# A change to a kernel

A Trainium2 kernel in raw Bass. Each change is traced through the code before it is run; then its result is given, and at the end why.

## The inputs

From the reference program:

~~~python
D_MODEL = 1024
BATCH = 1
SEQ = 1024
DEPTH = 1
DEC_BATCH = 8
DEC_SEQ = 16
PAST_LEN = 512
CHUNK = 64
N_META = 16
HEAD_DIM = 64
FOX_HEADS = 8
SWA_HEADS = 8
SWA_KV_HEADS = 2
WINDOW = 128
WINDOW_CHUNKS = WINDOW // CHUNK
SWA_BUF = min(WINDOW, PAST_LEN)
D_FF = 4 * D_MODEL
ROPE_THETA = 10000.0
Q_BLOCK = 128
EPS = 1e-6
FORGET_BIAS_INIT = 3.0
FOX_W = FOX_HEADS * HEAD_DIM
SWA_QW = SWA_HEADS * HEAD_DIM
SWA_KVW = SWA_KV_HEADS * HEAD_DIM
IN_SIZES = (FOX_W, FOX_W, FOX_W, FOX_HEADS, SWA_QW, SWA_KVW, SWA_KVW, D_MODEL, D_MODEL)
D_IN = sum(IN_SIZES)
kernel_name = "fox_swa_sink_meta_streaming_encoder_step"
_drawn_inputs = setup_inputs
def setup_inputs(seed: int = 0) -> dict:
    key = jax.random.key(seed)
    ks = jax.random.split(key, 20)
    nrm = lambda k, shape, scale: jax.random.normal(k, shape, jnp.float32) * scale
    return {
        'x_prompt': nrm(ks[0], (BATCH, SEQ, D_MODEL), 1.0),
        'x_sample': nrm(ks[1], (DEC_BATCH, DEC_SEQ, D_MODEL), 1.0),
        'cache_fox_k': nrm(ks[2], (DEPTH, DEC_BATCH, PAST_LEN, FOX_HEADS, HEAD_DIM), 1.0),
        'cache_fox_v': nrm(ks[3], (DEPTH, DEC_BATCH, PAST_LEN, FOX_HEADS, HEAD_DIM), 1.0),
        'cache_fox_logf': jax.nn.log_sigmoid(FORGET_BIAS_INIT + nrm(ks[4], (DEPTH, DEC_BATCH, PAST_LEN, FOX_HEADS), 1.0)),
        'cache_swa_k': nrm(ks[5], (DEPTH, DEC_BATCH, SWA_BUF, SWA_KV_HEADS, HEAD_DIM), 1.0),
        'cache_swa_v': nrm(ks[6], (DEPTH, DEC_BATCH, SWA_BUF, SWA_KV_HEADS, HEAD_DIM), 1.0),
        'meta_tokens': nrm(ks[7], (N_META, D_MODEL), 1.0),
        'w_in': nrm(ks[8], (DEPTH, D_MODEL, D_IN), D_MODEL ** -0.5),
        'b_forget': FORGET_BIAS_INIT + nrm(ks[9], (DEPTH, FOX_HEADS), 0.1),
        'attn_sinks': nrm(ks[10], (DEPTH, SWA_HEADS), 0.5),
        'w_o_fox': nrm(ks[11], (DEPTH, FOX_W, D_MODEL), FOX_W ** -0.5),
        'w_o_swa': nrm(ks[12], (DEPTH, SWA_QW, D_MODEL), SWA_QW ** -0.5),
        'w_out': nrm(ks[13], (DEPTH, D_MODEL, D_MODEL), D_MODEL ** -0.5),
        'g_pre_mix': 1.0 + nrm(ks[14], (DEPTH, D_MODEL), 0.05),
        'g_post_mix': 1.0 + nrm(ks[15], (DEPTH, D_MODEL), 0.05),
        'g_pre_mlp': 1.0 + nrm(ks[16], (DEPTH, D_MODEL), 0.05),
        'g_post_mlp': 1.0 + nrm(ks[17], (DEPTH, D_MODEL), 0.05),
        'w_up': nrm(ks[18], (DEPTH, D_MODEL, D_FF), D_MODEL ** -0.5),
        'w_down': nrm(ks[19], (DEPTH, D_FF, D_MODEL), D_FF ** -0.5),
    }
def setup_inputs(seed=0):
    import zlib
    import numpy as np
    out = dict(_drawn_inputs(seed))
    spreads = {}
    factors = {'attn_sinks': 8.0}
    for name, (base, spread) in spreads.items():
        noise = np.random.default_rng([zlib.crc32(name.encode()), seed]).standard_normal(out[name].shape)
        drawn = base * np.exp(spread * noise) if base else spread * noise
        out[name] = __import__('jax').numpy.asarray(drawn.astype(out[name].dtype))
    for name, factor in factors.items():
        out[name] = (out[name] * factor).astype(out[name].dtype)
    return out
~~~

## The kernel

This version passes the check below. Parts that the changes do not touch are left out, as marked.

~~~python
from contextlib import ExitStack
import concourse.bass as bass
from concourse import mybir
P = 128
F32 = mybir.dt.float32
F32R = mybir.dt.float32r
ALU = mybir.AluOpType
ACT = mybir.ActivationFunctionType
AX_X = mybir.AxisListType.X
D = 1024
KT = D // P
META, SEQ, STREAMS, NEW = 16, 1024, 8, 16
# ... lines 13 to 19 left out
HEADS, DH = 8, 64
# ... lines 21 to 38 left out
MB = META + P
# ... lines 40 to 43 left out
ITEMS = 64
# ... lines 45 to 66 left out
FOX_FILL = [4, 5] * 32 + [8] * 3
FOX_FILL_UNITS = list(range(4, 17))
SWA_FILL = [6] * 2 + [3] * 56 + [1] * 6 + [2] * 3
SWA_FILL_UNITS = list(range(19, 27))
# ... lines 71 to 77 left out
FOX_ENDS, SWA_ENDS = ends(FOX_FILL, FOX_FILL_UNITS), ends(SWA_FILL, SWA_FILL_UNITS)
SWA_HI = [[(m + 2, x) for e in range(STEPS) for m, c in SWA_ENDS[e] if c == 2 for x in range(2)
           if min(e + 1 + x, STEPS - 1) == s] for s in range(STEPS)]
FOX_CH = [sum(len(fox_chunks(m % 8)) for m in range(n)) for n in range(ITEMS + 1)]
SWA_CB = FOX_CH[ITEMS]
SAM_CB = SWA_CB + ITEMS
# ... lines 84 to 116 left out
def layer(nc, I, O, scratch):
    o_scr, sig_scr, h_scr = scratch
    keep = ExitStack()
    with keep:
        def sb(name, shape, dt=F32, ctx=keep):
            return ctx.enter_context(nc.sbuf_tensor(name, shape, dt))
        def sem(name):
            return keep.enter_context(nc.semaphore(name))
# ... lines 125 to 171 left out
        kk = [sb(f"kk{s}", [P, 8 * MB], F32R, A2) for s in range(2)]
        qs = [sb(f"qs{s}", [P, 1024], F32R, A2) for s in range(2)]
# ... lines 174 to 240 left out
        Uh = sb("Uh", [P, GRP * TOK], F32R, B3)
        Ul = sb("Ul", [P, GRP * TOK], F32R, B3)
        yacc = sb("yacc", [P, TT * D], ctx=B3)
        dh = sb("dh", [P, GRP * D], F32R, B3)
        dl = sb("dl", [P, GRP * D], F32R, B3)
        B3.close()
        Mk.close()
        E1 = ExitStack()
        hend = sb("hend", [P, TT * D], ctx=E1)
        gend = sb("gend", [P, D], ctx=E1)
        jend = sb("jend", [P, D], ctx=E1)
        E1.close()
        Xh3 = Xh[:, :].rearrange("p (k n) -> p k n", k=KT)
        Xl3 = Xl[:, :].rearrange("p (k n) -> p k n", k=KT)
        Mh3 = Mh[:, :].rearrange("p (k n) -> p k n", k=KT)
        Ml3 = Ml[:, :].rearrange("p (k n) -> p k n", k=KT)
        Oh3 = Oh[:, :].rearrange("p (k n) -> p k n", k=KT)
        Ol3 = Ol[:, :].rearrange("p (k n) -> p k n", k=KT)
        raw_full = [sem(f"raw_full{s}") for s in range(2)]
        w_hi, w_lo, w_part, w_half = sem("w_hi"), sem("w_lo"), sem("w_part"), sem("w_half")
        gemm_done = sem("gemm_done")
        bank_free = [sem(f"bank_free{c}") for c in range(3)]
        tp_full = sem("tp_full")
        tp_free = [sem(f"tp_free{s}") for s in range(2)]
        tp_hi = sem("tp_hi")
        sc_full, sc_free = sem("sc_full"), sem("sc_free")
        cst_in, cst_r, id_in, gpre_in = sem("cst_in"), sem("cst_r"), sem("id_in"), sem("gpre_in")
        x_in = [sem(f"x_in{t}") for t in range(10)]
        g_in, ssq_done, rstd_done, x_chain = sem("g_in"), sem("ssq_done"), sem("rstd_done"), sem("x_chain")
        sq_done, xs_done, x_hi, x_lo = sem("sq_done"), sem("xs_done"), sem("x_hi"), sem("x_lo")
        lf_chain, lf_act, lf_done, cum_out = sem("lf_chain"), sem("lf_act"), sem("lf_done"), sem("cum_out")
# ... lines 272 to 277 stand in the diff
        pv_done, o_half, o_done = sem("pv_done"), sem("o_half"), sem("o_done")
        o_out = [sem(f"o_out{x}") for x in range(2)]
        sink_set = sem("sink_set")
        sig_done, sig_out = sem("sig_done"), sem("sig_out")
        rope_sh, rope_mv, rope_a, rope_b = sem("rope_sh"), sem("rope_mv"), sem("rope_a"), sem("rope_b")
        vb_kept, qb_kept, kb_out = sem("vb_kept"), sem("qb_kept"), sem("kb_out")
        k_in, v_in = [sem(f"k_in{e}") for e in range(2)], [sem(f"v_in{e}") for e in range(2)]
        sam_free, s_stage, s_cs, s_red = sem("sam_free"), sem("s_stage"), sem("s_cs"), sem("s_red")
        s_exp, s_sum, s_ob, s_ot = sem("s_exp"), sem("s_sum"), sem("s_ob"), sem("s_ot")
        sg_in = [sem(f"sg_in{e}") for e in range(2)]
        o_hi, o_lo, m_sum, m_hi, m_lo = sem("o_hi"), sem("o_lo"), sem("m_sum"), sem("m_hi"), sem("m_lo")
        wo_hi, wo_lo = sem("wo_hi"), [sem(f"wo_lo{e}") for e in range(2)]
        raw3_full, wo_moved = sem("raw3_full"), sem("wo_moved")
        g2_in, g3_in, rv_done = sem("g2_in"), sem("g3_in"), sem("rv_done")
        xr_in = [sem(f"xr_in{e}") for e in range(2)]
        dn_full, dn_free = sem("dn_full"), sem("dn_free")
        hT_full, hT_free, h_hi = sem("hT_full"), [sem(f"hT_free{e}") for e in range(2)], sem("h_hi")
        h_done, hn_done, sq_a, sq_b = sem("h_done"), sem("hn_done"), sem("sq_a"), sem("sq_b")
        h_out = [sem(f"h_out{e}") for e in range(2)]
        u_hi, u_sq, u_lo, d_hi, d_lo = sem("u_hi"), sem("u_sq"), sem("u_lo"), sem("d_hi"), sem("d_lo")
        yn_done, y_done, y_out = sem("yn_done"), [sem(f"y_done{e}") for e in range(2)], sem("y_out")
        def cols_of(w, c0, reg=None, step=0):
            v = w.rearrange("(k p) n -> p k n", p=P)
            cs_ = bass.ds(reg * step + c0, P) if step else slice(c0, c0 + P)
            return [(lambda d: d[:, 0:4, :], v[:, 0:4, cs_]), (lambda d: d[:, 4:8, :], v[:, 4:8, cs_])]
        def cols_qb(reg):
            v = I["w_in"].rearrange("(k p) n -> p k n", p=P)
            return [(lambda d, g=g: d[:, :, g * DH:(g + 1) * DH],
                     v[:, :, bass.ds(reg * DH + (COL_QB + g * 4 * DH), DH)]) for g in range(2)]
        def cols_gate(g0, reg=None, step=0):
            return cols_of(I["w_in"], COL_GA + g0 * P, reg, step * P)
# ... lines 309 to 314 left out
        def hi(act, U, used=None):
            act.wait_ge(raw_full[U.slot], U.nth * 32 + 32)
            if not isinstance(U.n, int) or U.n >= 2:
                act.wait_ge(gemm_done, U.n * 3 - 3 if used is None else used)
# ... lines 319 to 325 left out
        def lo(pool, U):
            pool.wait_ge(w_hi, U.n + 1)
            for x in range(4):
                q = slice(256 * x, 256 * x + 256)
                nc.gpsimd.tensor_tensor(wl[U.slot][:, q], raw[U.slot][:, q], wh[U.slot][:, q].bitcast(F32),
                                        ALU.subtract).then_inc(w_lo if x == 3 else w_part, 1)
        def gemm(pe, U, c, cols, between=()):
# ... lines 333 to 337 left out
            for k in range(KT):
                ws = slice(k * P, (k + 1) * P)
# ... lines 340 to 353 left out
        def four(bank):
            return bank[:, :].rearrange("p (j n) -> p j n", j=4)
# ... lines 356 to 534 left out
        def ckb_load(sp, H):
            if H >= 2:
                sp.wait_ge(sc_free, FOX_CH[8 * H - 8])
            sp.wait_ge(cum_out, 16)
            sp.dma_start(ckb[H % 2][:, :], cum_rows[H:H + 1, 0:KEYS].to_broadcast([P, KEYS])).then_inc(ckb_in[H % 2], 16)
# ... lines 540 to 559 left out
        def fill_pe(pe, fill, units, s, a, b):
            first = sum(fill[:s])
            for n in range(first + a, first + b):
# ... lines 563 to 569 left out
                ws = slice(k * P, (k + 1) * P)
# ... lines 571 to 642 left out
            sp.wait_ge(rope_b, m)
            for h in range(4):
                o = h ^ 1
                sp.dma_start(sh[32 * h:32 * h + 32, 0:b - a], sh0[32 * o:32 * o + 32, 0:b - a]).then_inc(rope_mv, 16)
        def rope_dve(v, U, c, m, scale, dst):
            a, b = CHUNK_ALL[c]
            v.wait_ge(rope_sh, m * 4 + 4 if m < 6 else 24 + m - 5)
            nc.vector.scalar_tensor_tensor(dst[:, a:b], gb[c][:, 0:b - a], scale, nB[:, a:b],
                                           ALU.mult, ALU.mult).then_inc(bank_free[c], 1)
        def rope_pool(pool, U, c, m, dst):
            a, b = CHUNK_ALL[c]
            if m < 6:
                pool.wait_ge(rope_sh, m * 4 + 4)
            else:
                pool.wait_ge(rope_mv, 64 * (m - 5))
            nc.gpsimd.tensor_tensor(sh[:, 0:b - a], sh[:, 0:b - a], nC[:, a:b], ALU.mult).then_inc(rope_a, 1)
            pool.wait_ge(rope_a, m + 1)
            pool.wait_ge(bank_free[c], U.n + 1)
            nc.gpsimd.tensor_tensor(dst[:, a:b], dst[:, a:b], sh[:, 0:b - a], ALU.add).then_inc(rope_b, 1)
        def q_split_act(act, M, y):
            p, h, c0 = M // 4, M % 4 // 2, META + 512 * (M % 2)
            if M >= 2 and y == 0:
                act.wait_ge(sc_full, FOX_CH[4 * M - 4])
            if y == 0:
                unit_kept(act, u_q(p))
            x = DH * (h ^ y)
            nc.scalar.activation(qs[M % 2][x:x + DH, 0:512], nA[p % 2][DH * h:DH * h + DH, c0:c0 + 512],
                                 ACT.Copy).then_inc(q_hi, 1)
        def q_split_dve(v, M):
            p, h, c0 = M // 4, M % 4 // 2, META + 512 * (M % 2)
            hp = slice(DH * h, DH * h + DH)
# ... lines 674 to 679 stand in the diff
                act.wait_ge(sc_full, FOX_CH[8 * H - 8])
            unit_kept(act, u_k(H // 2))
            nc.scalar.activation(kk[H % 2][hp, 0:KEYS], nB[hp, 0:KEYS], ACT.Copy).then_inc(k_hi, 1)
        def k_split_dve(v, H):
            hp = slice(DH * (H % 2), DH * (H % 2) + DH)
            lp = slice(DH - DH * (H % 2), P - DH * (H % 2))
            v.wait_ge(k_hi, H + 1)
            nc.vector.tensor_tensor(kk[H % 2][lp, 0:KEYS], nB[hp, 0:KEYS], kk[H % 2][hp, 0:KEYS].bitcast(F32),
                                    ALU.subtract).then_inc(k_lo, 1)
        Vs4 = Vs[:, :].rearrange("p (h b x) -> p h b x", h=2, b=9)
        PTh3 = PTh[:, :].rearrange("p (b x) -> p b x", b=9)
        PTl3 = PTl[:, :].rearrange("p (b x) -> p b x", b=9)
        def heads_of(bank, a, b):
            return bank[:, P * a:P * b].rearrange("p (b h x) -> p h b x", b=b - a, h=2)
        def fox_at(n):
            return n // 8, n % 8
        def fox_scores_pe(pe, n, between=None):
            H, i = fox_at(n)
            w, M = fox_w(i), n // 4
# ... lines 699 to 714 stand in the diff
                last.then_inc(sc_full, 1)
        def fox_max_dve(v, n):
            H, i = fox_at(n)
            us, ms, parts = u[n % 2], 3 * (n % 4), fox_chunks(i)
            if n >= 2:
                v.wait_ge(tp_full, TURN[n - 2][-1] + 1)
            if i == 0:
                v.wait_ge(ckb_in[H % 2], 16 * (H // 2) + 16)
            for j, (a, b) in enumerate(parts):
                C = Count(FOX_CH[n] + j)
                v.wait_ge(sc_full, C.n + 1)
                if j:
                    v.wait_ge(sc_free, C.n)
                least = mx[:, ms + j - 1:ms + j] if j else 3e38
                nc.vector.tensor_tensor_reduce(us[:, a:b], sc[C.slot][:, 0:b - a], ckb[H % 2][:, a:b], 1.0, least,
                                               ALU.add, ALU.min, mx[:, ms + j:ms + j + 1]).then_inc(sc_free, 1)
        def fox_exp_act(act, n):
            us, m = u[n % 2][:, 0:fox_w(n % 8)], 3 * (n % 4) + len(fox_chunks(n % 8)) - 1
            act.wait_ge(sc_free, FOX_CH[n + 1])
            nc.scalar.activation(us, us, ACT.Exp, bias=mx[:, m:m + 1], scale=-1.0,
                                 accum_out=ssum[:, n % 4:n % 4 + 1]).then_inc(p_done, 1)
        def inv_dve(v, n):
            v.wait_ge(p_done, n + 1)
            nc.vector.reciprocal(rinv[:, n % 4:n % 4 + 1], ssum[:, n % 4:n % 4 + 1]).then_inc(sum_inv, 1)
        def scale_act(act, n, w):
            us = u[n % 2][:, 0:w]
            act.wait_ge(sum_inv, n + 1)
            nc.scalar.activation(us, us, ACT.Copy, scale=rinv[:, n % 4:n % 4 + 1]).then_inc(p_scaled, 1)
        def fox_tail_pool(pool, n):
            i = n % 8
            if n >= 2:
# ... lines 746 to 770 left out
        def fox_values_pe(pe, G):
            H, e = G // 4, G % 4
# ... lines 773 to 778 left out
            for j in range(2 * e + 3):
                x = P if j == 2 * e + 2 else 0
                vs = Vs4[:, H % 2, j, :]
# ... lines 782 to 789 left out
        def fox_out_dve(v, G):
            H, e = G // 4, G % 4
            o = 2 * P * (G % 2)
            if e == 0 and H >= 2:
                v.wait_ge(o_out[H % 2], 16 * (H // 2))
            v.wait_ge(o_half, G + 1)
            nc.vector.tensor_tensor(oT[DH * (H % 2):DH * (H % 2) + DH, 2 * P * e:2 * P * e + 2 * P], po[0:DH, o:o + 2 * P],
                                    tmp[0:DH, :], ALU.add).then_inc(o_done, 1)
        def fox_store_o(sp, H):
            sp.wait_ge(o_done, 4 * H + 4)
            sp.dma_start(o_scr[DH * H:DH * H + DH, :], oT[DH * (H % 2):DH * (H % 2) + DH, :]).then_inc(o_out[H % 2], 16)
# ... lines 801 to 879 left out
                if p < 4 and t in (5, 6, 7):
                    k_round_act(act, p, t - 5)
                if s % 4 in (1, 2) and (s + 3) // 4 < 16:
                    q_split_act(act, (s + 3) // 4, s % 4 - 1)
                if s % 8 == 4 and (s + 4) // 8 < 8:
                    k_split_act(act, (s + 4) // 8)
                for m, c in FOX_ENDS[s]:
                    if m in GATES:
                        gate_act(act, Unit(m), c, GATES.index(m))
                    elif m == U_KB:
                        rope_act(act, Unit(m), c, c, 1.0)
                    elif m in (u_q(1), u_q(2), u_q(3)):
                        q_keep(act, m, c, (m - 1) // 3)
                    if c == 2:
                        hi(act, Unit(m + 2))
        def fox_dve(v):
            for s in range(STEPS):
                p, t = divmod(s, 16)
                n = s - 2
                if 0 <= s - 1 < ITEMS:
                    inv_dve(v, s - 1)
                early = 1 if 0 <= n < ITEMS and len(TURN[n]) == 3 else 0
                if early:
                    fox_turned_dve(v, n, 0)
                if s < ITEMS:
                    fox_max_dve(v, s)
                if 0 <= n < ITEMS:
                    for j in range(early, len(TURN[n])):
                        fox_turned_dve(v, n, j)
                if p < 4 and t in (2, 3):
                    for r in ((0, 1) if t == 2 else (2,)):
# ... lines 911 to 916 stand in the diff
                    fox_out_dve(v, s // 2 - 2)
                for m, c in FOX_ENDS[s]:
                    if m == U_KB:
                        if c == 0:
                            v.wait_ge(tab_in, 32)
                            v.wait_ge(kv_out, 4 * 96)
                        rope_dve(v, Unit(m), c, c, 1.0, kbT)
                    elif m in (u_v(1), u_v(2), u_v(3)):
                        v_keep(v, m, c, (m - 1) // 3)
                    elif m in (u_k(1), u_k(2), u_k(3)):
                        k_keep(v, m, c, (m - 1) // 3)
        def fox_keep_pool(pool, p, m, sem_, dst, src, sign):
            unit_kept(pool, m)
            nc.gpsimd.tensor_scalar(part(dst, p, P), src[:, S0:S0 + P], sign, None, ALU.mult).then_inc(sem_, 1)
        def fox_pool(pool):
            pool.wait_ge(lf_done, 1)
            for s in range(STEPS):
                p, t = divmod(s, 16)
                if s < ITEMS:
                    fox_tail_pool(pool, s)
                for m, c in FOX_ENDS[s]:
                    if m == U_KB:
                        if c == 0:
                            pool.wait_ge(tab_in, 32)
                        rope_pool(pool, Unit(m), c, c, kbT)
                    if c == 2:
                        lo(pool, Unit(m + 2))
                if p < 3 and t == 6:
                    fox_keep_pool(pool, p + 1, u_q(p + 1), q_kept, qTs, nA[(p + 1) % 2], -1.0)
                if p < 3 and t == 11:
                    fox_keep_pool(pool, p + 1, u_k(p + 1), k_kept, kTs, nB, 1.0)
                if p < 3 and t == 15:
                    fox_keep_pool(pool, p + 1, u_v(p + 1), v_kept, vTs, nC, 1.0)
        def fox_sp(sp):
            for s in range(STEPS):
                p, t = divmod(s, 16)
                if s % 8 == 4 and 2 <= (s + 4) // 8 < 8:
                    ckb_load(sp, (s + 4) // 8)
                if p < 4 and t == 4:
                    kv_store(sp, p, V_ROUND[p], "fox_v_p", "fox_v_s")
                if p < 4 and t == 9:
                    kv_store(sp, p, K_ROUND[p], "fox_k_p", "fox_k_s")
                if s >= 11 and s % 8 == 3:
                    fox_store_o(sp, s // 8 - 1)
                for m, c in FOX_ENDS[s]:
                    if c == 2:
                        if m in GATES:
                            gate_store(sp, Unit(m), GATES.index(m))
                        load(sp, Unit(m + 4), parts_of(m + 4))
                if s == 58:
                    sp.wait_ge(tp_full, K_ROUND[3][-1] + 1)
                    sp.wait_ge(k_lo, 8)
                    sp.wait_ge(k_kept, 4)
                    sp.wait_ge(v_kept, 4)
# ... lines 971 to 995 left out
        kk3 = [k_[:, :].rearrange("p (b n) -> p b n", n=MB) for k_ in kk]
        def keys_of(gp):
            return kbT[gp, META:KEYS].rearrange("p (b n) -> p b n", n=P)
        def metas_of(gp):
            return kbT[gp, 0:META].rearrange("p (o n) -> p o n", o=1).to_broadcast([DH, 8, META])
        def pre_act(act):
            act.wait_ge(rope_b, 3)
            for g in range(2):
                gp = slice(DH * g, DH * g + DH)
                nc.scalar.activation(kk3[g][gp, :, META:MB], keys_of(gp), ACT.Copy).then_inc(k_hi, 1)
                nc.scalar.activation(kk3[g][gp, :, 0:META], metas_of(gp), ACT.Copy).then_inc(k_hi, 1)
# ... lines 1007 to 1022 left out
            act.wait_ge(tp_full, R.n + 1)
            if j == 0:
                nc.scalar.activation(Vs4[0:META, :, 0:1, 0:DH], heads_of(tp[R.slot], 0, 1)[0:META], ACT.Copy).then_inc(tp_hi, 1)
            a, b = (1, 4) if j == 0 else (0, 4) if j == 1 else (0, 1)
            nc.scalar.activation(Vs4[:, :, 4 * j + a:4 * j + b, 0:DH], heads_of(tp[R.slot], a, b), ACT.Copy).then_inc(tp_hi, 1)
            nc.scalar.activation(vball[:, 512 * j:512 * j + 512], tp[R.slot][:, :], ACT.Copy).then_inc(tp_hi, 1)
        def pre_dve(v):
            for c in range(3):
                vb_keep(v, c)
            for g in range(2):
                gp, lp = slice(DH * g, DH * g + DH), slice(DH - DH * g, P - DH * g)
                v.wait_ge(k_hi, 8 + 2 * g + 2)
                nc.vector.tensor_tensor(kk3[g][lp, :, META:MB], keys_of(gp), kk3[g][gp, :, META:MB].bitcast(F32),
                                        ALU.subtract).then_inc(k_lo, 1)
                nc.vector.tensor_tensor(kk3[g][lp, :, 0:META], metas_of(gp), kk3[g][gp, :, 0:META].bitcast(F32),
                                        ALU.subtract).then_inc(k_lo, 1)
            for c in range(3):
                rope_dve(v, Unit(U_QB0), c, 3 + c, -SCALE, nA[0])
                if c == 1:
                    for h in range(2):
                        qb_split_dve(v, 0, h)
                    for j in range(2):
                        pre_round_dve(v, j)
            pre_round_dve(v, 2)
        def pre_round_dve(v, j):
            R = Count(SWA_PRE + j)
            v.wait_ge(tp_hi, HI_PRE + (3, 5, 7)[j])
            if j == 0:
                nc.vector.tensor_tensor(Vs4[0:META, :, 0:1, DH:P], heads_of(tp[R.slot], 0, 1)[0:META],
                                        Vs4[0:META, :, 0:1, 0:DH].bitcast(F32), ALU.subtract).then_inc(vs_done, 1)
            a, b = (1, 4) if j == 0 else (0, 4) if j == 1 else (0, 1)
            nc.vector.tensor_tensor(Vs4[:, :, 4 * j + a:4 * j + b, DH:P], heads_of(tp[R.slot], a, b),
                                    Vs4[:, :, 4 * j + a:4 * j + b, 0:DH].bitcast(F32), ALU.subtract).then_inc(tp_free[R.slot], 1)
        def pre_pool(pool):
            lo(pool, Unit(U_VB + 2))
            unit_kept(pool, U_VB)
            nc.gpsimd.tensor_copy(vbs[:, 0:P], nA[1][:, S0:S0 + P]).then_inc(vb_kept, 1)
            nc.gpsimd.tensor_copy(vbs[:, P:P + META], nA[1][:, 0:META]).then_inc(vb_kept, 1)
            for c in range(3):
                rope_pool(pool, Unit(U_QB0), c, 3 + c, nA[0])
            lo(pool, Unit(U_QB0 + 2))
        def pre_sp(sp):
            load(sp, Unit(U_VB + 4), parts_of(U_VB + 4))
            for j in range(4):
                round_read(sp, Count(SWA_PRE + j))
            for name, b in (("swa_v_p", 8), ("swa_v_s", 9), ("swa_k_p", 10), ("swa_k_s", 11)):
                sp.dma_start(O[name], vball[:, P * b:P * b + P]).then_inc(kb_out, 16)
            sp.dma_start(O["fox_f_p"][0:SEQ, :].rearrange("(j t) h -> t j h", t=P),
                         lfT[:, 0:64].rearrange("t (j h) -> t j h", j=8)).then_inc(kb_out, 16)
            sp.dma_start(O["fox_f_p"][SEQ:KEYS, :], lfT[0:META, 64:72]).then_inc(kb_out, 16)
            sp.dma_start(O["fox_f_s"], lfT[:, 72:80]).then_inc(kb_out, 16)
            load(sp, Unit(U_QB0 + 4), parts_of(U_QB0 + 4))
        def swa_at(n):
            return n // 16, n % 16 // 2, n % 2
        def qb_split_act(act, M, y):
            u_, c0, h = M // 4, META + 2 * P * (M % 4), y // 2
            if M >= 2 and y == 0:
                act.wait_ge(sc_full, SWA_CB + 4 * M - 4)
            if y == 0:
                act.wait_ge(rope_b, 3 + 3 * u_ + (0, 1, 1, 2)[M % 4] + 1)
            x = DH * (h ^ (y % 2))
            nc.scalar.activation(qs[M % 2][x:x + DH, 2 * P * h:2 * P * h + 2 * P],
                                 nA[u_ % 2][DH * h:DH * h + DH, c0:c0 + 2 * P], ACT.Copy).then_inc(q_hi, 1)
        def qb_split_dve(v, M, h):
# ... lines 1087 to 1092 stand in the diff
            return MB if i == 0 else 2 * MB
# ... lines 1094 to 1109 stand in the diff
            b, bias = swa_width(i), T_BAND0 if i == 0 else T_BAND
            C, ms = Count(SWA_CB + n), 3 * (n % 4)
            if n == 0:
                v.wait_ge(cst_r, 4)
            if n >= 2:
                v.wait_ge(tp_full, SWA_RB + n - 1)
            v.wait_ge(sc_full, C.n + 1)
            nc.vector.tensor_tensor_reduce(u[n % 2][:, 0:b], sc[C.slot][:, 0:b], cst[:, bias:bias + b], 1.0,
                                           nsink[:, 2 * u_ + h:2 * u_ + h + 1], ALU.add, ALU.min,
                                           mx[:, ms:ms + 1]).then_inc(sc_free, 1)
        def swa_sink_pool(pool, n):
            u_, i, h = swa_at(n)
            b = swa_width(i)
            if n >= 2 and i == 0:
                pool.wait_ge(tp_full, SWA_RB + n - 1)
            elif n >= 2:
                pool.wait_ge(p_done, ITEMS + n - 1)
            nc.gpsimd.tensor_copy(u[n % 2][:, b:b + 1], nsink[:, 2 * u_ + h:2 * u_ + h + 1]).then_inc(sink_set, 1)
        def swa_exp_act(act, n):
            u_, i, h = swa_at(n)
            us, m = u[n % 2][:, 0:swa_width(i) + 1], 3 * (n % 4)
            act.wait_ge(sc_free, SWA_CB + n + 1)
            act.wait_ge(sink_set, n + 1)
            nc.scalar.activation(us, us, ACT.Exp, bias=mx[:, m:m + 1], scale=-1.0,
                                 accum_out=ssum[:, n % 4:n % 4 + 1]).then_inc(p_done, 1)
        def swa_slices(i):
            return (0, META) if i == 0 else (0, META, MB + META)
        def swa_turn_pe(pe, n):
            pe.wait_ge(p_scaled, ITEMS + n + 1)
            round_fill(pe, Count(SWA_RB + n), [u[n % 2][:, c:c + P] for c in swa_slices(n % 16 // 2)])
        def swa_place(n):
# ... lines 1141 to 1194 left out
        def swa_act(act):
            for s in range(STEPS):
# ... lines 1197 to 1206 left out
                for m, c in SWA_ENDS[s]:
# ... lines 1208 to 1214 left out
            half_act(act, 2 * GROUPS - 1, GROUPS + 2 * (GROUPS - 1))
        def swa_dve(v):
            for s in range(STEPS):
                if 0 <= s - 1 < ITEMS:
                    inv_dve(v, ITEMS + s - 1)
                if s < ITEMS:
                    swa_max_dve(v, s)
                if 0 <= s - 2 < ITEMS:
                    swa_turned_dve(v, s - 2)
                if s % 4 in (1, 3) and s // 4 + 1 < 16:
                    qb_split_dve(v, s // 4 + 1, s % 4 // 2)
                if s >= 6 and s % 2 == 0:
                    swa_out_dve(v, s // 2 - 3)
                for m, c in SWA_ENDS[s]:
                    if m not in GATES:
                        u_ = (m - 17) // 2
                        if c == 0 and u_ == 1:
                            v.wait_ge(vb_kept, 2)
                        rope_dve(v, Unit(m), c, 3 + 3 * u_ + c, -SCALE, nA[u_ % 2])
                if s % 16 == 10:
                    qbs_dve(v, s // 16)
            swa_out_dve(v, GROUPS - 1)
        def qbs_dve(v, u_):
            v.wait_ge(rope_b, 3 + 3 * u_ + 3)
            for h in range(2):
                g, r = (2 * u_ + h) // 4, (2 * u_ + h) % 4
                nc.vector.tensor_scalar(qbs[DH * g:DH * g + DH, P * r:P * r + P], nA[u_ % 2][DH * h:DH * h + DH, S0:S0 + P],
                                        -1.0, None, ALU.mult).then_inc(qb_kept, 1)
        def swa_pool(pool):
            for s in range(STEPS):
                if s == 0:
# ... lines 1246 to 1252 stand in the diff
                for m, x in SWA_HI[s]:
                    if x == 1:
                        lo(pool, Unit(m))
        def swa_sp(sp):
            for s in range(STEPS):
                if s >= 13 and s % 8 == 5:
                    swa_store_o(sp, (s - 13) // 16, (s - 13) // 8 % 2)
                for m, c in SWA_ENDS[s]:
                    if m not in GATES:
                        rope_move_sp(sp, c, 3 + 3 * ((m - 17) // 2) + c)
                    elif c == 2:
                        gate_store(sp, Unit(m), GATES.index(m))
                for m, x in SWA_HI[s]:
                    if x == 1 and m <= 26:
                        load(sp, Unit(m + 2), parts_of(m + 2))
                if s == 58:
                    sp.wait_ge(rope_b, 15)
                    sp.wait_ge(q_hi, 32 + 4 * 15 + 4)
                    sp.wait_ge(q_lo, 16 + 2 * 15 + 2)
                    sp.wait_ge(qb_kept, 8)
                    sam_caches(sp, Sam(0, 0))
            swa_store_o(sp, 3, 1)
        SAM_ROUNDS = 10
        cfk = I["cache_fox_k"].rearrange("o b (t p) h d -> (o b) p t (h d)", p=P)
        cfv = I["cache_fox_v"].rearrange("o b (t p) h d -> (o b) p t (h d)", p=P)
        csk = I["cache_swa_k"].rearrange("o b p g d -> (o b) p (g d)")
        csv = I["cache_swa_v"].rearrange("o b p g d -> (o b) p (g d)")
        clg = I["cache_fox_logf"].rearrange("o b (t p) h -> (o b) p t h", p=P)
        clf4 = clf[:, :].rearrange("p (b t h) -> p b t h", b=STREAMS, t=4)
        osT3 = osT.rearrange("p (k n) -> p k n", k=8)
        class Sam:
# ... lines 1284 to 1317 left out
        def sam_pool(pool, it):
            for e in range(2):
                S = Sam(it, e)
                used = at(pool, S.chunk(0).n)
                apart(pool)
                pool.wait_ge(sc_full, used)
# ... lines 1324 to 1331 left out
                for h in range(2):
                    hp = slice(DH * h, DH * h + DH)
# ... lines 1334 to 1337 left out
                    nc.gpsimd.tensor_copy(qz3[hp, :, NEW * h:NEW * h + NEW], b_cols(qTs[hp, :], 4, S.b)).then_inc(s_stage, 1)
                    nc.gpsimd.tensor_copy(qzs4[hp, :, h, :], b_cols(qbs[hp, :], 4, S.b)).then_inc(s_stage, 1)
# ... lines 1340 to 1351 left out
        def sam_scores_pe(pe, S):
            rounds_read(pe, [S.round(j) for j in (0, 1, 2, 3, 5)])
            pe.wait_ge(s_cs, S.b * 4 + 4)
            for c in range(2):
                bank = chunk_slot(pe, S.chunk(c))
                a, b = c * PK // 2, (c + 1) * PK // 2
                nc.tensor.matmul(bank[:, 0:b - a], nselr[:, :], cs3[:, a:b], start=True, stop=False)
                for j in range(4):
                    last = nc.tensor.matmul(bank[32 * j:32 * j + 32, 0:b - a], qz[:, 32 * j:32 * j + 32],
                                            KcT[:, PK * j + a:PK * j + b], start=False, stop=True)
                if c == 1:
                    last = nc.tensor.matmul(bank[:, 320:480], qzs[:, :], kall[:, :], start=True, stop=True)
                last.then_inc(sc_full, 1)
# ... lines 1365 to 1423 left out
        def sam_rest_act(act, S, following):
            for j, dst, src in ((5, kall[:, 32:160], slice(0, P)), (6, vn[:, :], slice(0, NEW))):
# ... lines 1426 to 1442 left out
        def sam_rest_dve(v, S, following):
# ... lines 1444 to 1460 left out
            v.wait_ge(sc_full, S.chunk(0).n + 1)
            nc.vector.tensor_reduce(mxs[:, 0:1], sc[0][:, 0:half], AX_X, ALU.max).then_inc(s_red, 1)
            v.wait_ge(sc_full, S.chunk(1).n + 1)
# ... lines 1464 to 1488 left out
        def sam_out_dve(v, S):
# ... lines 1490 to 1492 left out
            for h in range(2):
                hp = slice(DH * h, DH * h + DH)
                nc.vector.tensor_copy(osT3[hp, 0:4, bass.ds(S.b * NEW, NEW)], pf[hp, :, h, :]).then_inc(o_done, 1)
# ... lines 1496 to 1521 left out
        def mix_parts(f, reg=None):
            out = []
            for j, w in enumerate(("w_o_fox", "w_o_swa")):
                v = I[w].rearrange("(k p) n -> p k n", p=P)
                cs_ = slice(f * P, f * P + P) if reg is None else bass.ds(reg * (2 * P) + f * P, P)
# ... lines 1527 to 1541 left out
        def sg_load(sp, s, f, reg=None):
            for dst, base in ((sga, 0), (sgb, D)):
                rows = slice(base + f * P, base + f * P + P) if reg is None else bass.ds(reg * (2 * P) + (base + f * P), P)
# ... lines 1545 to 1567 left out
        class Mix:
            def __init__(self, it, s):
# ... lines 1570 to 1572 left out
                self.used = it * 4 + (U_MIX + 2 * s)
# ... lines 1574 to 1576 left out
        def mix_pe(pe, M, y, c):
            if y == 0 and c == 0:
                pe.wait_ge(w_lo, M.U.n + 1)
            pe.wait_ge(bank_free[c], M.used + y)
            a, b = 384 * c, 384 * c + 384
            for k in range(4):
                ws = slice((4 * y + k) * P, (4 * y + k + 1) * P)
# ... lines 1584 to 1602 left out
        def mix_pool(pool, M, c):
            pool.wait_ge(bank_free[c], M.used + 2)
# ... lines 1605 to 1613 left out
        def mix_tile_dve(v, M, between=None):
# ... lines 1615 to 1692 left out
        def out_pe(pe, tiles):
# ... lines 1694 to 1696 left out
            for k in range(KT):
# ... lines 1698 to 1706 left out
                for t in tiles:
                    ts = slice(P * t, P * t + P)
                    for h in range(2):
                        bank = dn[(2 * t + h) % 4]
                        hs = slice(512 * h, 512 * h + 512)
                        for j, (m_, w_) in enumerate(((Mh3, hi_), (Mh3, lo_), (Ml3, hi_))):
                            last = nc.tensor.matmul(bank[:, :], m_[:, k, ts], w_[:, hs],
# ... lines 1714 to 1763 left out
        def out_dve_a(v, t):
# ... lines 1765 to 1770 left out
            for h in range(2):
                hs = slice(512 * h, 512 * h + 512)
# ... lines 1773 to 1853 left out
        def mlp_up_pe(pe, g, j, c):
# ... lines 1855 to 1861 left out
            for k in range(KT):
                ws = slice(P * k, P * k + P)
# ... lines 1864 to 1867 left out
        def mlp_up_act(act, g, j, c):
# ... lines 1869 to 1874 left out
            us = slice(TOK * j + 384 * c, TOK * j + 384 * c + 384)
            nc.scalar.activation(Uh[:, us], rl[m % 2], ACT.Square).then_inc(u_hi, 1)
        def mlp_up_dve(v, g, j, c):
            m = up_at(g, j, c)
            us = slice(TOK * j + 384 * c, TOK * j + 384 * c + 384)
# ... lines 1880 to 1886 left out
        def mlp_down_pe(pe, g, t, h):
# ... lines 1888 to 1895 left out
            for j in range(GRP):
                us = slice(TOK * j + P * t, TOK * j + P * t + P)
                ds_ = slice(D * j + 512 * h, D * j + 512 * h + 512)
# ... lines 1899 to 1960 left out
        def _(sp):
# ... lines 1962 to 1966 left out
            for H in range(2):
                ckb_load(sp, H)
# ... lines 1969 to 1995 left out
        def _(act):
# ... lines 1997 to 2015 left out
            def mix_step(M, more):
                for c in range(3):
                    mix_act(act, M, c)
                if more:
                    hi(act, ahead(M.U), used=M.g + 6)
# ... lines 2021 to 2030 left out
            act.wait_ge(m_lo, 24)
            for t in range(TT):
                out_act_a(act, t)
                out_act_b(act, t)
                if t >= 1:
                    split_act(act, t - 1, Mh3, 0, hb, hT_full, h_hi, 0)
                if t in (3, 5):
                    mlp_hi(act, 0, t // 4, 0)
            for j, c in FIRST_UP:
                mlp_up_act(act, 0, j, c)
            split_act(act, TT - 1, Mh3, 0, hb, hT_full, h_hi, 0)
            def group(g):
                if not isinstance(g, int) or g > 0:
                    mlp_hi(act, g, 0, 0)
                    mlp_hi(act, g, 1, 0)
                mlp_hi(act, g, 0, 1)
                for j in range(GRP):
                    for c in range(3):
                        if not begun(g, j, c):
                            mlp_up_act(act, g, j, c)
                    if j + 2 < GRP:
                        mlp_hi(act, g, j + 2, 0)
                    if j + 1 < GRP:
                        mlp_hi(act, g, j + 1, 1)
            groups(act, group)
            for t in range(TT):
                end_act(act, t)
        @block.vector
        def _(v):
            norm_dve(v)
            for c in range(3):
# ... lines 2062 to 2067 stand in the diff
            for c in range(3):
                v_keep(v, 3, c, 0)
            fox_dve(v)
            pre_dve(v)
            swa_dve(v)
            attention_done(v)
            nc.vector.memset(one8[:, :], 1.0).then_inc(one_set, 1)
            streams(v, sam_first_dve, sam_rest_dve)
            enter_mix(v)
            split_o_dve(v)
            mix_tile_dve(v, Mix(0, 0))
            mix_tile_dve(v, Mix(0, 1))
            with v.Fori(1, 3) as it:
                for s in range(2):
                    mix_tile_dve(v, Mix(it, s))
            mix_tile_dve(v, Mix(3, 0))
            mix_tile_dve(v, Mix(3, 1))
            for k in range(2, 8, 2):
                out_lo(v, nc.vector.tensor_tensor, k)
            out_move_dve(v)
            v.wait_ge(g2_in, 32)
            v.sem_inc(u_lo, U_B)
            for t in range(TT):
                out_dve_a(v, t)
                out_dve_b(v, t)
                if t >= 1:
                    split_dve(v, t - 1, Mh3, Ml3, hb, h_hi, hT_free)
            for j, c in FIRST_UP:
                mlp_up_dve(v, 0, j, c)
            split_dve(v, TT - 1, Mh3, Ml3, hb, h_hi, hT_free)
            def group(g):
                for j in range(GRP):
                    for c in range(3):
                        if not begun(g, j, c):
                            mlp_up_dve(v, g, j, c)
                for t in range(TT):
                    for h in range(2):
                        mlp_down_dve(v, g, t, h)
                    if isinstance(g, int) and g > 0 and t:
                        end_dve(v, t - 1)
            groups(v, group)
            end_dve(v, TT - 1)
        @block.gpsimd
        def _(pool):
            for n in range(2):
                lo(pool, Unit(n))
            for n in range(2, 5):
                lo(pool, Unit(n))
            fox_keep_pool(pool, 0, 1, q_kept, qTs, nA[0], -1.0)
            lo(pool, Unit(5))
            fox_keep_pool(pool, 0, 2, k_kept, kTs, nB, 1.0)
            fox_keep_pool(pool, 0, 3, v_kept, vTs, nC, 1.0)
            fox_pool(pool)
            pre_pool(pool)
            swa_pool(pool)
            attention_done(pool)
            for t_ in (qz[:, :], qzs[:, :], Ps[:, PK:544], cs3[:, :].bitcast(F32), vst[:, :]):
                nc.gpsimd.memset(t_, 0.0).then_inc(zero_s, 1)
            pool.wait_ge(zero_s, 5)
            nc.gpsimd.tensor_copy(nselr[0:64, :], cst[0:64, T_NSEL:T_NSEL + P]).then_inc(zero_s, 1)
            pool.wait_ge(zero_s, 6)
            for dst, src in ((kall[:, 0:META], kbT[:, 0:META]), (vst[:, 32:48], vbs[:, P:P + META])):
                nc.gpsimd.tensor_copy(dst, src).then_inc(zero_s, 1)
            pool.wait_ge(zero_s, 8)
            nc.gpsimd.tensor_copy(cs3[64:80, PAST:PK], cst[64:80, T_NEW:T_NEW + NEW]).then_inc(zero_s, 1)
            for h in range(HEADS):
                nc.gpsimd.tensor_copy(nselr[64:80, NEW * h:NEW * h + NEW], ident[64:80, 64:80]).then_inc(zero_s, 1)
            pool.wait_ge(zero_s, 17)
            with pool.Fori(0, 4) as it:
                sam_pool(pool, it)
            def mix_step(M, more):
                for c in range(3):
                    mix_pool(pool, M, c)
                if more:
                    lo(pool, ahead(M.U))
            with pool.Fori(0, 3) as it:
                for s in range(2):
                    mix_step(Mix(it, s), True)
            mix_step(Mix(3, 0), False)
            for k in (1, 0):
                out_lo(pool, nc.gpsimd.tensor_tensor, k)
            mix_step(Mix(3, 1), False)
            for k in range(3, 8, 2):
# ... lines 2151 to 2240 left out
    arrays, I = {}, {}
# ... lines 2242 to 2244 left out
        I[name] = nc.dram_tensor(f"in_{name}", a.shape, F32, kind="ExternalInput").ap()
    for name in ("w_in", "w_o_fox", "w_o_swa", "w_out", "w_up", "w_down"):
        I[name] = I[name].rearrange("o k n -> (o k) n")
# ... lines 2248 to 2257 left out
~~~

## The check

Each version is built for the chip and then run in the instruction-level simulator with its race detector on. The run must end, and the outputs must be finite and agree with the reference within bounds. A version can fail by a data race, a semaphore race, a deadlock, NaN or inf, wrong values, a read of memory that it has not written, or a refusal by the build. The simulator fills memory that was never written with NaN and refuses most reads of bytes that still belong to an earlier tile. The race detector takes semaphore waits and drains, with what follows from them, as order. Queue order serves between TensorE's matmuls and transposes, except in the row-tile case below; on another engine it does not order a compute instruction's write after an earlier compute instruction's read, whatever the distance. It also counts as data races, when nothing orders them, two engines on one PSUM bank and 32-partition quadrant, reads included; two matmuls from different row tiles of one tiling mode into one bank and quadrant; and two Pool instructions in which different Q7 cores both read or both write the same 16 partitions, the cores being counted from each operand's start partition. A wait on an engine's compute instruction covers its earlier compute instructions. Most reads of SBUF or PSUM bytes last written under another tensor's name are refused, padding included.

## Change 1, to the kernel above

~~~diff
--- before.py
+++ after.py
@@ -272,6 +272,7 @@
         ckb_in = [sem(f"ckb_in{h}") for h in range(2)]
         zero_s, one_set, tail_zero = sem("zero_s"), sem("one_set"), sem("tail_zero")
         q_kept, k_kept, v_kept = sem("q_kept"), sem("k_kept"), sem("v_kept")
+        q_zero = sem("q_zero")
         q_hi, q_lo, k_hi, k_lo, vs_done = sem("q_hi"), sem("q_lo"), sem("k_hi"), sem("k_lo"), sem("vs_done")
         kv_out, tab_in = sem("kv_out"), sem("tab_in")
         p_done, sum_inv, p_scaled = sem("p_done"), sem("sum_inv"), sem("p_scaled")
@@ -674,6 +675,8 @@
             v.wait_ge(q_hi, 2 * M + 1)
             nc.vector.tensor_tensor(qs[M % 2][hp, 512:1024], nA[p % 2][hp, c0:c0 + 512],
                                     qs[M % 2][hp, 0:512].bitcast(F32), ALU.subtract).then_inc(q_lo, 1)
+        def q_zero_dve(v, M, x):
+            nc.vector.memset(qs[M % 2][x:x + DH, 512:1024].bitcast(F32), 0.0).then_inc(q_zero, 1)
         def k_split_act(act, H):
             hp = slice(DH * (H % 2), DH * (H % 2) + DH)
             if H >= 2:
@@ -699,16 +702,17 @@
             if n % 4 == 0:
                 pe.wait_ge(q_hi, 2 * M + 2)
                 pe.wait_ge(q_lo, M + 1)
+                pe.wait_ge(q_zero, M + 1)
             if i == 0:
                 pe.wait_ge(k_lo, H + 1)
-            qc, hp = P * (i % 4), slice(DH * (H % 2), DH * (H % 2) + DH)
+            qc = P * (i % 4)
             for j, (a, b) in enumerate(fox_chunks(i)):
                 if j == 2 and between is not None:
                     between()
                 C = Count(FOX_CH[n] + j)
                 bank = chunk_slot(pe, C)
                 nc.tensor.matmul(bank[:, 0:b - a], qs[M % 2][:, qc:qc + P], kk[H % 2][:, a:b], start=True, stop=False)
-                last = nc.tensor.matmul(bank[:, 0:b - a], qs[M % 2][hp, 512 + qc:512 + qc + P], kk[H % 2][hp, a:b],
+                last = nc.tensor.matmul(bank[:, 0:b - a], qs[M % 2][:, 512 + qc:512 + qc + P], kk[H % 2][:, a:b],
                                         start=False, stop=(b < w))
                 if b == w:
                     last = nc.tensor.matmul(bank[:, b - a - P:b - a], ident_r[:, :], mask_r[:, :], start=False, stop=True)
@@ -911,6 +915,9 @@
                         v_round_dve(v, p, r)
                 if s % 4 == 2 and (s + 2) // 4 < 16:
                     q_split_dve(v, (s + 2) // 4)
+                if s % 4 == 3 and (s + 2) // 4 < 16:
+                    M = (s + 2) // 4
+                    q_zero_dve(v, M, DH - DH * (M // 2 % 2))
                 if s % 8 == 5 and (s + 3) // 8 < 8:
                     k_split_dve(v, (s + 3) // 8)
                 if s >= 4 and s % 2 == 0:
@@ -1087,6 +1094,8 @@
             u_, c0 = M // 4, META + 2 * P * (M % 4)
             hp, gp = slice(DH * h, DH * h + DH), slice(DH * (u_ // 2), DH * (u_ // 2) + DH)
             v.wait_ge(q_hi, 32 + 4 * M + 2 * h + 1)
+            if h == 0 and M % 8 < 2:
+                q_zero_dve(v, M, DH - DH * (u_ // 2))
             nc.vector.tensor_tensor(qs[M % 2][gp, 512 + 2 * P * h:512 + 2 * P * h + 2 * P], nA[u_ % 2][hp, c0:c0 + 2 * P],
                                     qs[M % 2][hp, 2 * P * h:2 * P * h + 2 * P].bitcast(F32), ALU.subtract).then_inc(q_lo, 1)
         def swa_width(i):
@@ -1094,16 +1103,16 @@
         def swa_scores_pe(pe, n):
             u_, i, h = swa_at(n)
             g, M = u_ // 2, n // 4
-            gp = slice(DH * g, DH * g + DH)
             if n == 0:
                 pe.wait_ge(k_lo, 12)
             if n % 4 < 2:
                 pe.wait_ge(q_hi, 32 + 4 * M + 2 + 2 * h)
                 pe.wait_ge(q_lo, 16 + 2 * M + 1 + h)
+                pe.wait_ge(q_zero, 16 + 2 * g + M % 8 % 2 + 1 if M % 8 < 2 else 18 + 2 * g)
             bank = chunk_slot(pe, Count(SWA_CB + n))
             qc, w, c = 2 * P * h + P * (i % 2), swa_width(i), MB * max(i - 1, 0)
             nc.tensor.matmul(bank[:, 0:w], qs[M % 2][:, qc:qc + P], kk[g][:, c:c + w], start=True, stop=False)
-            nc.tensor.matmul(bank[:, 0:w], qs[M % 2][gp, 512 + qc:512 + qc + P], kk[g][gp, c:c + w],
+            nc.tensor.matmul(bank[:, 0:w], qs[M % 2][:, 512 + qc:512 + qc + P], kk[g][:, c:c + w],
                              start=False, stop=True).then_inc(sc_full, 1)
         def swa_max_dve(v, n):
             u_, i, h = swa_at(n)
@@ -1246,7 +1255,7 @@
                     swa_sink_pool(pool, 0)
                 if s + 1 < ITEMS:
                     swa_sink_pool(pool, s + 1)
-                for m, c in SWA_ENDS[s]:
+                for m, c in SWA_ENDS[s - 2] if s >= 2 else ():
                     if m not in GATES:
                         u_ = (m - 17) // 2
                         rope_pool(pool, Unit(m), c, 3 + 3 * u_ + c, nA[u_ % 2])
@@ -2062,6 +2071,7 @@
                 lf_dve_z(v, c)
             lf_dve(v)
             q_split_dve(v, 0)
+            q_zero_dve(v, 0, DH)
             for c in range(3):
                 k_keep(v, 2, c, 0)
             k_split_dve(v, 0)
~~~

### Trace

1. Hunks in order.
 - `q_zero = sem("q_zero")`: one new semaphore.
 - `q_zero_dve`: a VectorE memset of `qs[M % 2][x:x + DH, 512:1024]`, viewed as F32, that increments `q_zero`.
 - `fox_scores_pe`: new wait `q_zero >= M + 1`; the second matmul takes all 128 rows of `qs` and `kk`.
 - `fox_dve`: memset at `s % 4 == 3` for `M = (s + 2) // 4`.
 - `qb_split_dve`: memset when `h == 0 and M % 8 < 2`.
 - `swa_scores_pe`: new wait on `q_zero`; second matmul over 128 rows.
 - `swa_pool`: `rope_pool` taken from `SWA_ENDS[s - 2]`, two steps later.
 - Vector prologue: `q_zero_dve(v, 0, DH)` after `q_split_dve(v, 0)`.

2. Fox values: is the added half of the contraction zero? `q_split_dve` puts the low part in `hp = DH*h`, with `h = M % 4 // 2`. The memset uses `DH - DH * (M // 2 % 2)`, and `M // 2 % 2` equals `M % 4 // 2`. M=1: low part at 0:64, zeros at 64:128. M=2: low part at 64:128, zeros at 0:64. M=15: h=1, zeros at 0:64. The prologue with M=0 uses 64. In `kk[H % 2]`, `hp` holds the high part and `lp` the low part, both written over 0:KEYS before `k_lo >= H + 1`. The extra products are 0 times a finite k_lo, so the sum is unchanged.

3. Fox counts. Prologue gives 1. Steps with `s % 4 == 3`: s=3 gives M=1 (count 2), s=7 gives M=2 (3), s=31 gives M=8 (9), s=59 gives M=15 (16); s=63 gives 16 and is excluded. PE at n=4M waits `M + 1`. They match, and only VectorE increments.

4. Fox reuse: can the memset for M overwrite bytes that PE still reads for M-2? `q_split_act` waits `sc_full >= FOX_CH[4 * M - 4]`, which covers every item below 4M-4, the last of M-2 being 4M-5. `q_split_dve` at step 4M-2 waits `q_hi >= 2M + 1`, and the memset follows on VectorE at step 4M-1. So those PE reads are over. The low part of M now lands on the zeros of M-2 (M=2 writes 64:128 of `qs[0]`, zeroed by M=0); PE had waited for those zeros and its reads finished by the same chain. The write after write is ordered too.

5. Could the later memset close a cycle with PE? At s=3 VectorE passes `fox_max_dve(3)`, the turned rounds of item 1 and one V round before it gives count 2. PE needs 2 for item 4. `fox_max_dve(3)` needs the scores of item 3 and `TURN[1]`, both work of PE before item 4 if PE walks one item per step. The V round at t=3 must likewise be filled before item 4's scores. The PE loop is left out, so this ordering is not shown; the VectorE placement in step 3, ahead of `fox_max_dve(4)`, is consistent with it. At s=7 and s=59 no V round intervenes except at t=3 of each p (s=19, 35, 51), the same pattern. No printed line closes a cycle.

6. Prologue memset on new bytes: `qs[0][64:128, 512:1024]`, first write. `qs` lives in A2 and its earlier tenant is in omitted lines. The preceding `q_split_dve(0)` has waited `q_hi >= 1`, after ACT's `unit_kept`, and writes the same columns in partitions 0:64. A tenant spanning all partitions is covered alike; nothing printed shows one confined to the upper half. For M=1 the memset comes at step 3, after the corresponding split.

7. SWA values. The low part is in `gp = DH * (u_ // 2)`; zeros must be in the other half. M=0,1: zeros at 64:128. M=2 to 7 write low parts only at 0:64 and high parts only in columns 0:512, so the zeros survive. M=8,9: zeros at 0:64, and low parts at 64:128 through M=15. The memset spans 512:1024, thus both h column ranges. `kk3[g]` has both halves filled, META and band, behind `k_lo >= 12`. Leftovers from fox: M=14 left low data at 64:128 of `qs[0]`; M=0's memset clears exactly that. M=15 and M=1 do the same for `qs[1]`.

8. SWA counts: 16 after fox, then 17 (M=0), 18 (M=1), 19 (M=8), 20 (M=9). PE waits: M=0 is 17, M=1 is 16+0+1+1=18, M=5 is 18, M=8 is 16+2+0+1=19, M=9 is 20, M=15 is 20. All are right, and n%4 of 0 and 1 both carry the wait.

9. SWA reuse. M=0 and M=1: VectorE already passed `fox_max_dve(63)`, whose `sc_full` wait covers all fox scores. M=8: `qb_split_dve(8, 0)` at s=29 waits `q_hi >= 65`; ACT had waited `sc_full >= SWA_CB + 28`, so items 24 to 27 (M=6) are finished. M=9 at s=33: `SWA_CB + 32` covers M=7. The following subtraction goes to the other 64 partitions, so the two neighbours do not overlap.

10. Operand legality. The memset starts at partition 0 or 64, 64 rows, in SBUF. The bitcast to F32 writes plain zeros, exact in F32R. The matmuls now use one full row tile in both terms, so no different row tiles meet in a bank. `hp` and `gp` are gone from the score functions and not used in the printed bodies. The new `M` in `fox_dve` shadows nothing.

11. Pool delay: are any ropes lost at the end? SWA fill is 6, 6, then 3 per step; each chunk is 8. Unit 19 ends by that arithmetic at 1, 3, 5; unit 21 at 16, 19, 21; unit 23 at 32, 35, 37. `ends` itself is omitted, but these lie far from STEPS=67. Delayed, they run at 3,5,7; 18,21,23; 34,37,39.

12. Does the delay starve SP? `rope_move_sp` for m waits `rope_b >= m`, i.e. the previous rope. SP step 3 (m=7) needs Pool's rope m=6, at Pool step 3, which needs `rope_mv >= 64` from SP step 1. SP step 5 needs Pool step 5, which needs SP step 3. SP 21 (m=11) needs Pool 21 (m=10), which needs SP 19. Each cycle goes back two steps or more. Pool's sink copy at step 3 (item 4) waits only for `p_done` of item 2. `lo(21)` falls at step 7, after rope m=8, which needs SP step 5; SP's load at step 7 comes later. No loop.

13. Does the delay break a consumer? `sh` is overwritten only after `rope_b >= m`, so the single buffer is safe. Pool's `bank_free[c] >= U.n + 1` may be met late; further increments come after this one because PE refills behind the bank's release. M=4's split at s=13 needs `rope_b` 7 (Pool step 3). M=8 at s=29 and M=12 at s=45 have ropes by 23 and 39. `qbs_dve` at 26, 42 and 58 waits 9, 12, 15, given by steps 7, 23, 39. SP at 58 waits `rope_b` 15 and `q_lo` 48; the last memset (M=9) precedes that on VectorE.

14. Weighing. No fault is found. The riskiest new access is the memset of `qs[0]` rows 0:64 for M=8 over bytes that PE read for M=6, closed by `act.wait_ge(sc_full, SWA_CB + 4 * M - 4)` followed by VectorE's `q_hi` wait. The residue is the omitted PE order of step 5, where a deadlock would need item 4M's scores ahead of step 4M-1's work. The forecast is a pass.

Verdict before the run: it passes the check (chance of passing: 86 in 100).

### Result

The version passed the check. It also gave the right result on a Trainium2 chip.

## Why change 1 passed

A near version failed with a data race:

~~~text
RaceCondition: Serialization hazard (Pool instruction with Q7 core 4 writing SBUF partitions 64-79 then Pool instruction with Q7 core 0 writing SBUF partitions 64-79): the earlier instruction is Pool instruction #26 and engine Pool is only synchronized with Pool instructions through #17 when the current instruction issues; two Q7 cores both reading, or both writing, the same 16 SBUF partitions at the same time can corrupt data and hang the Pool engine (seen on trn2 hardware). Make the Pool engine wait for the earlier instruction's completion before it issues the current one.
Earlier instruction:
[cut]
~~~

From that version to this one (the hunks that bear on the fault; 5 others are left out):

~~~diff
--- before.py
+++ after.py
@@ -676,8 +676,6 @@
             nc.vector.tensor_tensor(qs[M % 2][hp, 512:1024], nA[p % 2][hp, c0:c0 + 512],
                                     qs[M % 2][hp, 0:512].bitcast(F32), ALU.subtract).then_inc(q_lo, 1)
-        def q_zero_pool(pool, M, x, used):
-            if used > 0:
-                pool.wait_ge(sc_full, used)
-            nc.gpsimd.memset(qs[M % 2][x:x + DH, 512:1024].bitcast(F32), 0.0).then_inc(q_zero, 1)
+        def q_zero_dve(v, M, x):
+            nc.vector.memset(qs[M % 2][x:x + DH, 512:1024].bitcast(F32), 0.0).then_inc(q_zero, 1)
         def k_split_act(act, H):
             hp = slice(DH * (H % 2), DH * (H % 2) + DH)
@@ -2076,4 +2072,5 @@
             lf_dve(v)
             q_split_dve(v, 0)
+            q_zero_dve(v, 0, DH)
             for c in range(3):
                 k_keep(v, 2, c, 0)
@@ -2128,6 +2125,4 @@
                 lo(pool, Unit(n))
             fox_keep_pool(pool, 0, 1, q_kept, qTs, nA[0], -1.0)
-            for M in range(2):
-                q_zero_pool(pool, M, DH, 0)
             lo(pool, Unit(5))
             fox_keep_pool(pool, 0, 2, k_kept, kTs, nB, 1.0)
~~~

The easiest place to break was the engine that writes the new zeros. `nc.vector.memset(qs[M % 2][x:x + DH, 512:1024].bitcast(F32), 0.0)` runs on VectorE, and `x` is 64 for the first blocks. The near version issued the same write as `nc.gpsimd.memset`. With start partition 64, Q7 core 0 writes 64-79. An earlier start-0 Pool instruction over all partitions has core 4 writing 64-79. The message names exactly those cores and says that Pool was synchronized only through #17 while #26 was the earlier one.

The pair is cut off. Likely the second is the prologue's `q_zero_pool(pool, M, DH, 0)`, placed behind `fox_keep_pool(pool, 0, 1, q_kept, qTs, nA[0], -1.0)` with no wait on it. The deciding rule comes from the message and the check's text. The Trainium skill's GPSIMD page adds that consecutive Pool instructions are no barrier between Q7 cores.

On VectorE the zeros have no Q7 split. Their reuse is ordered by `act.wait_ge(sc_full, FOX_CH[4 * M - 4])`, or `SWA_CB + 4 * M - 4` for M=8 and M=9 of the window part, followed by VectorE's `q_hi` wait; for M=0 and M=1 of the window part VectorE's own `sc_full` wait in `fox_max_dve(63)` covers the old reads. PE reads them only after its `q_zero` wait. Zeros multiply finite halves of `kk`, so the widened matmul adds nothing.

The trace in hindsight. The forecast was right. Steps 4 and 9 decided it by ordering the memset after PE's old reads, and steps 3 and 8 by matching counts: 16 after the fox part, then 17, 18, 19 and 20. Steps 2 and 7 place the zeros in the half opposite the low part. The trace did not ask which engine should write a range starting at partition 64, nor check Q7 cores for the moved `rope_pool`, so the risk shown by the near run went unnamed. Step 5 rested on the omitted PE loop, step 6 on the unseen tenant of the bytes and step 11 on the omitted `ends`; the pass settles all three for the simulator, and the chip gave the right result in its run.

To carry over. When a write to a half range starting at partition 64 is added, check its engine first: on Pool, core 0 then serves 64-79, so it needs a wait that covers, or an explicit drain after, any earlier start-0 Pool instruction in which core 4 writes those partitions.
